# A change to a kernel

A Trainium2 kernel in raw Bass. Each change is traced through the code before it is run; then its result is given, and at the end why.

## The inputs

From the reference program:

~~~python
D_MODEL = 1024
BATCH = 1
SEQ = 512
DEPTH = 2
CHUNK = 64
HEAD_DIM = 64
CONV_WIDTH = 4
ROPE_THETA = 10000.0
EPS = 1e-6
N_BRANCH = 4
LRU_WIDTH = D_MODEL
LRU_BLOCKS = D_MODEL // HEAD_DIM
LRU_BLOCK = LRU_WIDTH // LRU_BLOCKS
LRU_C = 8.0
SSD_WIDTH = D_MODEL
SSD_HEAD_DIM = 64
SSD_HEADS = SSD_WIDTH // SSD_HEAD_DIM
SSD_GROUPS = 2
SSD_STATE = 128
SSD_CONV_CH = SSD_WIDTH + 2 * SSD_GROUPS * SSD_STATE
SWA_HEADS = D_MODEL // HEAD_DIM
SWA_KV_HEADS = 4
SWA_WIDTH = SWA_HEADS * HEAD_DIM
SWA_KV_WIDTH = SWA_KV_HEADS * HEAD_DIM
WINDOW = 128
WINDOW_CHUNKS = WINDOW // CHUNK
DIFF_HEADS = D_MODEL // (2 * HEAD_DIM)
DIFF_WIDTH = DIFF_HEADS * 2 * HEAD_DIM
Q_BLOCK = 128
IN_SIZES = (LRU_WIDTH, LRU_WIDTH,
            SSD_WIDTH, SSD_CONV_CH, SSD_HEADS,
            SWA_WIDTH, SWA_KV_WIDTH, SWA_KV_WIDTH, SWA_WIDTH,
            DIFF_WIDTH, DIFF_WIDTH, DIFF_WIDTH, DIFF_WIDTH,
            N_BRANCH * D_MODEL)
D_IN = sum(IN_SIZES)
~~~

The reference program's inputs, by name, type and shape:

~~~text
x: float32 [1, 512, 1024]
pre_norm_g: float32 [2, 1024]
w_in: float32 [2, 1024, 15376]
b_merge: float32 [2, 4096]
lru_conv_w: float32 [2, 4, 1024]
lru_conv_b: float32 [2, 1024]
lru_w_r: float32 [2, 16, 64, 64]
lru_b_r: float32 [2, 1024]
lru_w_i: float32 [2, 16, 64, 64]
lru_b_i: float32 [2, 1024]
lru_lambda: float32 [2, 1024]
ssd_conv_w: float32 [2, 4, 1536]
ssd_conv_b: float32 [2, 1536]
ssd_dt_bias: float32 [2, 16]
ssd_a_log: float32 [2, 16]
ssd_d: float32 [2, 16]
ssd_norm_g: float32 [2, 1024]
swa_sinks: float32 [2, 16]
diff_lq1: float32 [2, 64]
diff_lk1: float32 [2, 64]
diff_lq2: float32 [2, 64]
diff_lk2: float32 [2, 64]
diff_norm_g: float32 [2, 128]
w_branch: float32 [2, 4, 1024, 1024]
w_out: float32 [2, 1024, 1024]
post_norm_g: float32 [2, 1024]
~~~

## The kernel

This version passes the check below. Parts that the changes do not touch are left out, as marked.

~~~python
import math
from contextlib import ExitStack
import numpy as np
import concourse.bass as bass
from concourse import mybir
F32 = mybir.dt.float32
F16 = mybir.dt.float16
BF16 = mybir.dt.bfloat16
ACT = mybir.ActivationFunctionType
ALU = mybir.AluOpType
AX = mybir.AxisListType.X
P = 128
D = 1024
S = 512
L = 2
KT = D // P
ST = S // P
HD = 64
# ... lines 19 to 54 left out
SLOT = {(k, i): p for p, (k, i, _, _) in enumerate(PANELS)}
# ... lines 56 to 66 left out
DIFF0 = SLOT[("qd", 0)] + 5
DIFF_END = {DIFF0 + 4 * h + 5: h for h in range(4)}
# ... lines 69 to 76 left out
ROWS_OUT_AT = SUMS_IN + 5
ROWS_IN_AT = {SUMS_IN + 6: 0, SUMS_IN + 7: 1}
ROWS_IN_AT.update({SSD_SLOT[_q] + 3: _q + 2 for _q in range(6)})
# ... lines 80 to 86 stand in the diff
    "load0": 624, "lru_a2": 8, "lru_beta": 4, "lru_bw": 8, "lru_gates": 8, "lru_par": 1, "lru_v": 8, "lru_vv": 8,
    "lru_w": 8, "lru_ww": 8, "lru_y": 8, "m_acc": 24, "m_hi": 8, "m_lo": 8, "out_sq": 8, "pool_chain": 8,
    "post_in": 16, "pre_ss": 4, "rope_dma": 832, "rope_done": 13, "rope_hi": 26, "rope_lo": 26, "rope_sin": 13,
    "rope_stack": 576, "rows_in": 16, "second_in": 16, "sp_exp": 1, "sp_in": 1, "ssd_T": 8, "ssd_exp": 8, "ssd_g": 8,
    "ssd_mt": 8, "ssd_norm": 2, "ssd_out": 8, "ssd_read": 8, "ssd_ss": 2, "ssd_st": 6, "ssd_fall": 8, "ssd_x": 8,
    "ssd_y": 8, "step_in": 16, "sw_T": 16, "sw_Ta": 16, "sw_e": 16, "sw_m": 16, "sw_n": 16, "sw_o": 16, "sw_s": 16,
    "sw_vE": 3, "sw_y": 16, "tile_done": 160, "wbd_in": 64, "wbd_zero": 1, "x_new": 4, "xn_T": 16, "xn_ready": 4,
    "xt_done": 10, "xt_read": 10, "y_hi": 32, "y_lo": 32, "yb_hi": 8, "yb_lo": 8,
}
ENTERED_BY_PARTS = {"xn_T", "h_hi", "h_lo"}
# ... lines 97 to 104 stand in the diff
        return 8, 9
    if p in SSD_SLOT:
        return 11, 14
# ... lines 108 to 131 left out
K_ID, K_TRI, K_ONES, K_COS, K_SIN = 0, 128, 256, 384, 896
# ... lines 133 to 137 left out
def program(nc, x, w_in, w_branch, w_out, w_r, w_i, cols_a, cols_b, rows, post_g, consts, out):
    ctx = ExitStack()
    with ctx:
# ... lines 141 to 146 left out
        X = sb("X", [P, 11264])
        Y = sb("Y", [P, 8416])
# ... lines 149 to 152 left out
        K = sb("K", [P, K_KEPT])
# ... lines 154 to 161 left out
        PS = ctx.enter_context(nc.psum_tensor("PS", [P, 8, 512], F32))
        ident, tri, ones = (K[:, a:a + P] for a in (K_ID, K_TRI, K_ONES))
# ... lines 164 to 190 left out
        vD = [X[:, 6144 + 1024 * b:7168 + 1024 * b].bitcast(F16).rearrange("p (h c n) -> p h c n", h=2, c=ST) for b in range(2)]
# ... lines 192 to 195 left out
        qC = [Y[:, 3072 + 1024 * b:4096 + 1024 * b].bitcast(F16).rearrange("p (u c t n) -> p t u c n", u=2, c=8, t=2) for b in range(2)]
        qC_chunks = [Y[:, 3072 + 1024 * b:4096 + 1024 * b].bitcast(F16).rearrange("p (u c n) -> p u c n", u=2, c=8) for b in range(2)]
        gC = [Y[:, 5120 + 1024 * b:6144 + 1024 * b].rearrange("p (u s) -> p u s", u=2) for b in range(2)]
        wbd = Y[:, 3072:5120].rearrange("p (t r n) -> p t r n", t=8, r=2)
        dtw = Y[:, 2048:2176].rearrange("p (k n) -> p k n", k=KT)
        dtws = Y[:, 2176:2304].bitcast(F16).rearrange("p (h k n) -> p h k n", h=2, k=KT)
        seg = [Y[:, 3072:4096].rearrange("p (j l) -> p j l", j=8), M[:, 6:8, :].rearrange("p u (j l) -> p (u j) l", j=4)]
        est = Y[:, 4096:5120].rearrange("p (j l) -> p j l", j=8)
        xdt, xw, state, yt = (Y[:, 5120 + 512 * i:5632 + 512 * i].rearrange("p (j n) -> p j n", j=8) for i in range(4))
        gm = Y[:, 7168:7296]
        dtv, dta, cs, ecs, dend, cdec = (Y[:, 7296 + 64 * i:7360 + 64 * i].rearrange("p (c j) -> p c j", c=ST) for i in range(6))
        spw = Y[:, 7680:8400].rearrange("p (i n) -> p i n", n=72)
        ea = Y[:, 8400:8416]
# ... lines 209 to 216 stand in the diff
        pg = Y[:, 0:1024]
        Mseq = M[:, :, :].rearrange("p a b -> p (a b)").rearrange("p (s n) -> p s n", s=ST)
        rowsA, rowsB = X[0:A_N, 8192:8192 + P], X[0:B_N, 8192 + P:8192 + 2 * P]
        wo = X[:, 0:8192].bitcast(F16).rearrange("p (h k n) -> p h k n", h=2, k=KT)
# ... lines 221 to 227 left out
        drin = small[:, 48:52].rearrange("p (e t) -> p e t", e=2)
# ... lines 229 to 241 left out
        names = ["cols_in", "first_in", "step_in", "second_in", "rows_in", "first_turned", "first_cols", "first_hi",
# ... lines 243 to 245 left out
                 "cs_ready", "dec_ready", "lru_par", "conv_first", "lru_gates", "lru_a", "lru_v", "lru_w", "lru_a2",
                 "lru_vv", "lru_ww", "lru_beta", "lru_bw", "lru_y", "y_hi", "y_lo", "conv_tanh", "conv_silu",
# ... lines 248 to 259 stand in the diff
            if p < OUT0:
                return wsp[:, p % NB, h]
# ... lines 262 to 291 left out
        def start_tensor(pe, layer):
            pe.wait_ge(s["cols_in"], at("cols_in", 32, layer))
            pe.transpose(PS[:, 4, 0:A_N], rowsA, ident[0:A_N, 0:A_N])
            pe.transpose(PS[:, 5, 0:B_N], rowsB, ident[0:B_N, 0:B_N]).then_inc(s["first_turned"], 1)
# ... lines 296 to 329 left out
        def turned_lo(dve, layer, last):
            for k in range(KT):
                dve.wait_ge(s["h_hi"], at("h_hi", KT * last + k + 1, layer))
                tokens = late if last else early
                dve.scalar_tensor_tensor(out=hT[:, 1, k, tokens], in0=turned_at(k, last), scalar=colA[:, A_G + k:A_G + k + 1],
                                         in1=hT[:, 0, k, tokens], op0=ALU.mult, op1=ALU.subtract).then_inc(s["h_lo"], 1)
# ... lines 336 to 338 left out
        def _(sp):
# ... lines 340 to 348 left out
            sp.dma_start(Y[:, 0:K_N - K_KEPT], consts[:, K_KEPT:K_N]).then_inc(s["masks_in"], 16)
            sp.dma_start(K[:, K_COS:K_KEPT], consts[:, K_COS:K_KEPT]).then_inc(s["tables_in"], 16)
            def one_layer(layer, nxt):
# ... lines 352 to 363 left out
                def load_rows_of_sums(q):
# ... lines 365 to 369 left out
                        sp.wait_ge(s["lru_y"], at("lru_y", 8, layer))
                    if q >= 2:
# ... lines 372 to 377 stand in the diff
                        sp.wait_ge(s["cs_rows"], at("cs_rows", 1, layer))
                        sp.dma_start(sums[layer], csT).then_inc(s["rows_out"], 16)
                    if p in ROWS_IN_AT:
                        load_rows_of_sums(ROWS_IN_AT[p])
                    if p >= 4 and PANELS[p - 4][0] in ROTATED:
# ... lines 383 to 385 left out
                        for t, (own, other) in enumerate(((slice(0, HD), slice(HD, P)), (slice(HD, P), slice(0, HD)))):
# ... lines 387 to 389 left out
                                moves = ((kD[i % 2][other, t], kD[i % 2][own, t]), (kloD[i % 2][other, t], kloD[i % 2][own, t]))
                            else:
# ... lines 392 to 397 stand in the diff
                            sp.wait_ge(s["rope_done"], at("rope_done", rope_index(p - 2), layer))
                        for a, b in ((0, 32), (32, 0), (64, 96), (96, 64)):
# ... lines 400 to 416 left out
        def _(pe):
            pe.wait_ge(s["consts_in"], 16)
            start_tensor(pe, 0)
            def one_layer(layer, nxt):
                def mm(o, a, b, start, stop):
                    return pe.matmul(o, a, b, start=start, stop=stop, skip_group_check=True)
# ... lines 423 to 499 left out
                def before(p):
# ... lines 501 to 514 left out
                    if SWA0 < p <= SWA0 + 8:
                        for e in range(2):
                            n = 2 * (p - 1 - SWA0) + e
                            pe.wait_ge(s["sw_n"], at("sw_n", n + 1, layer))
                            if n >= 2:
                                pe.wait_ge(s["sw_y"], at("sw_y", n - 1, layer))
# ... lines 521 to 549 left out
                    if DIFF0 <= p < DIFF0 + 16:
                        for e in range(2):
                            n = 2 * (p - DIFF0) + e
                            h2, u, i = n // 8, (n // 4) % 2, n % 4
                            if n % 8 == 0:
                                pe.wait_ge(s["rope_stack"], at("rope_stack", stacked_after(6 + 2 * h2), layer))
# ... lines 556 to 562 stand in the diff
                                o = PS[:, 4 + 2 * e + t, 0:(i + 1) * P]
                                q, keys = qD[h2 % 2][:, t, u, i * P:i * P + P], slice(0, (i + 1) * P)
                                mm(o, q, kD[h2 % 2][:, t, u, keys], True, False)
                                mm(o, q, kloD[h2 % 2][:, t, u, keys], False, False)
                                last = mm(o[:, i * P + HD:i * P + P], maskQ, maskK[:, P + HD:PW], False, True)
                            last.then_inc(s["df_s"], 1)
                def between(p):
# ... lines 570 to 586 left out
                    if p in SSD_SLOT:
# ... lines 588 to 593 left out
                        if c > 0:
                            pe.wait_ge(s["ssd_st"], at("ssd_st", 3 * g + c, layer))
                            last = mm(PS[:, 6, :], CT[:, g, c * P:c * P + P], state.rearrange("p j n -> p (j n)"), True, True)
# ... lines 597 to 609 stand in the diff
                            n = 2 * (p - 1 - SWA0) + e
                            j, i = divmod(n, 4)
                            if n == 0:
                                pe.wait_ge(s["sw_vE"], at("sw_vE", 3, layer))
                            pe.wait_ge(s["sw_Ta"], at("sw_Ta", n + 1, layer))
                            for c in range(2):
                                keys = (vC if c else vE)[:, i, HD * j:HD * j + HD]
                                for t in range(2):
                                    o = PS[HD * t:HD * t + HD, 5 + 2 * e, 0:PW].rearrange("p (u n) -> p u n", u=2)[:, :, HD * c:HD * c + HD]
                                    last = mm(o, keys, sPT[:, e, 2 * c:2 * c + 2, HD * t:HD * t + HD], True, True)
                            last.then_inc(s["sw_o"], 1)
# ... lines 621 to 634 left out
                def middle(p):
                    if p in TURN_OF:
                        i = TURN_OF[p]
                        for u in range(2):
                            n = [8, 0, 2, 4, 6].index(i) * 2 + u
                            pe.wait_ge(s["conv_silu"], at("conv_silu", conv_tiles(SLOT[("conv", i)]) - 8 + 1 + u, layer))
                            if n == 0:
                                pe.wait_ge(s["dec_ready"], at("dec_ready", 1, layer))
# ... lines 643 to 648 left out
                            for q in range(ST):
                                last = pe.transpose(PS[:, 5 + 2 * u, q * P:q * P + P], src[:, q * P:q * P + P], ident)
                            last.then_inc(s["xt_done"], 1)
                    if p in SSD_END:
# ... lines 653 to 655 left out
                        for t in range(4):
                            for c in range(ST):
                                last = pe.transpose(PS[:, 4 + t, c * P:c * P + P], z[g][:, c, t * P:t * P + P], ident)
                            last.then_inc(s["ssd_T"], 1)
                def values(p):
                    if DIFF0 < p <= DIFF0 + 16:
# ... lines 662 to 678 stand in the diff
                        h2 = DIFF_END[p]
                        pe.wait_ge(s["df_n"], at("df_n", h2 + 1, layer))
                        for u in range(2):
                            wait_bank(2 * p + 2 + u)
                            for i in range(4):
                                last = pe.transpose(PS[:, (2 * p + 2 + u) % 4, P * i:P * i + P], dO[:, 4 * u + i, :], ident)
                            last.then_inc(s["df_nT"], 1)
# ... lines 686 to 694 left out
                def turn_last(k):
# ... lines 696 to 698 left out
                    pe.transpose(turned_at(k, 1), Mseq[:, 3, k * P:k * P + P], ident).then_inc(s["xn_T"], 1)
# ... lines 700 to 777 left out
        def _(act):
# ... lines 779 to 800 left out
            def one_layer(layer, nxt):
                def link(ins):
                    chain[0] += 1
                    ins.then_inc(s["act_chain"], 1)
                    act.wait_ge(s["act_chain"], chain[0])
# ... lines 806 to 812 left out
                def copy(o, i, scale=1.0):
                    return act.activation(o, i, ACT.Copy, scale=scale)
                def evacuate(p, u):
# ... lines 816 to 843 left out
                    elif kind in ROTATED:
# ... lines 845 to 849 left out
                        copy(rraw[:, u, :], bank, IWS if kind in ("kc", "kd") else IWS / 8).then_inc(s["act_free"], 1)
                    elif kind == "vd":
                        if i >= 2:
                            act.wait_ge(s["df_o"], at("df_o", 8 * (i - 1), layer))
                        copy(vD[i % 2][:, 0, 2 * u:2 * u + 2, :].rearrange("p c n -> p (c n)"), bank, IWS).then_inc(s["vd_hi"], 1)
                    elif kind == "vc":
                        copy(vC[:, 2 * u:2 * u + 2, :].rearrange("p c n -> p (c n)"), bank, IWS).then_inc(s["act_free"], 1)
                    elif kind == "out":
                        square = 3072 + S * (2 * i + u)
                        act.activation(Y[:, square:square + S], bank, ACT.Square, accum_out=part[:, i, u:u + 1]).then_inc(s["out_sq"], 1)
# ... lines 860 to 872 left out
                def exponentials(p):
                    if DIFF0 <= p < DIFF0 + 16:
                        for e in range(2):
# ... lines 876 to 881 stand in the diff
                            act.activation(dsum[:, e], dsum[:, e], ACT.Copy, scale=1.0 / PV_SCALE).then_inc(s["df_e"], 1)
                def local_turned(p):
                    if SWA0 < p <= SWA0 + 8:
                        for e in range(2):
                            n = 2 * (p - 1 - SWA0) + e
                            act.wait_ge(s["sw_T"], at("sw_T", n + 1, layer))
                            if n >= 2:
                                act.wait_ge(s["sw_o"], at("sw_o", n - 1, layer))
                            copy(sPT[:, e].rearrange("p g n -> p (g n)"), PS[:, 5 + 2 * e, :]).then_inc(s["sw_Ta"], 1)
                def before(p):
                    if p in SCAN_SLOT:
                        for u in range(2):
                            t = 2 * SCAN_SLOT[p] + u
                            act.wait_ge(s["lru_y"], at("lru_y", t + 1, layer))
                            copy(Y_HI[0][:, t, :], hbuf[:, u, :]).then_inc(s["y_hi"], 1)
# ... lines 897 to 926 left out
                def between(p):
# ... lines 928 to 938 left out
                    if p == MIXES_IN:
                        act.wait_ge(s["lam_e"], at("lam_e", 1, layer))
                        act.activation(lsum, lsum, ACT.Exp).then_inc(s["lam_e"], 1)
                    if p == SUMS_IN:
                        act.wait_ge(s["cs_done"], at("cs_done", 1, layer))
                        act.wait_ge(s["cs_ready"], at("cs_ready", 1, layer))
                        act.activation(ecs.rearrange("p c j -> p (c j)"), PS[:, 5, 0:64], ACT.Exp)
# ... lines 946 to 959 stand in the diff
                        for u in range(2):
                            act.wait_ge(s["df_y"], at("df_y", 2 * h2 + u + 1, layer))
                            if h2 == 0 and u == 0:
                                act.wait_ge(s["tile_done"], at("tile_done", 2 * (SLOT[("br", 7)] + 1), layer))
                            copy(Y_HI[1][:, 2 * h2 + u, :], dy[:, u, :]).then_inc(s["y_hi"], 1)
                    if p in TURN_OF:
                        i = TURN_OF[p]
                        for u in range(2):
# ... lines 968 to 970 left out
                            if i == 8:
                                copy(Bseq[:, :, P * u:P * u + P], src).then_inc(s["xt_read"], 1)
                            else:
                                t = (i + u) % 4
                                copy(xs[i // 4][:, :, P * t:P * t + P], src, 0.5).then_inc(s["xt_read"], 1)
                    if p in SSD_END:
                        g = SSD_END[p]
                        for t in range(4):
# ... lines 979 to 984 stand in the diff
                    if DIFF0 < p <= DIFF0 + 16:
                        for e in range(2):
                            n = 2 * (p - 1 - DIFF0) + e
                            act.wait_ge(s["df_o"], at("df_o", n + 1, layer))
                            copy(dO[:, n % 8, :], PS[:, 5 + 2 * e, 0:P], 1.0 / PV_SCALE)
                            if n >= 2:
                                act.wait_ge(s["df_or"], at("df_or", n - 1, layer))
                            act.activation(dsq[:, e], PS[:, 5 + 2 * e, 0:P], ACT.Square, scale=1.0 / PV_SCALE, accum_out=dss[:, (n // 8) % 2, n % 8:n % 8 + 1])\
                                .then_inc(s["df_or"], 1)
                    if p > 0 and PANELS[p - 1][0] in ROTATED:
                        rotated_hi(p)
                def head_root(p):
                    if p + 1 in DIFF_END:
                        h2 = DIFF_END[p + 1]
                        act.wait_ge(s["df_or"], at("df_or", 8 * h2 + 8, layer))
                        act.activation(dss[:, h2 % 2], dss[:, h2 % 2], ACT.Sqrt, scale=1.0 / P, bias=eps).then_inc(s["df_sq"], 1)
                        act.activation(small[:, 100:101], eps, ACT.Exp)
                def rotated_hi(p):
# ... lines 1003 to 1006 left out
                    if kind in ("qd", "kd") and i >= 2:
                        act.wait_ge(s["df_s"], at("df_s", 8 * (i - 1), layer))
# ... lines 1009 to 1011 left out
                    for t in range(2):
                        copy(dst[HD * t:HD * t + HD, t], by_chunks(kind, rcos[HD * t:HD * t + HD])).then_inc(s["rope_hi"], 1)
# ... lines 1014 to 1022 left out
                def after(p):
# ... lines 1024 to 1027 left out
                    if SWA0 < p <= SWA0 + 8:
                        for e in range(2):
                            n = 2 * (p - 1 - SWA0) + e
                            j, i = divmod(n, 4)
                            act.wait_ge(s["sw_y"], at("sw_y", n + 1, layer))
                            if n == 0:
                                act.wait_ge(s["tile_done"], at("tile_done", 2 * (SLOT[("br", 3)] + 1), layer))
                            copy(Y_HI[0][:, 2 * j:2 * j + 2, i * P:i * P + P], sy[:, e]).then_inc(s["y_hi"], 1)
                    if PANELS[p][0] == "br" and PANELS[p][1] >= 12:
                        i = PANELS[p][1] - 12
                        for u in range(2):
# ... lines 1039 to 1041 left out
                            copy(Y_HI[0][:, 2 * i + u, :], M[:, 2 * i + u, :], 1.0 / P).then_inc(s["m_hi"], 1)
                for p in range(NP):
                    decays(p)
                    exponentials(p)
                    local_turned(p)
                    if p > 0:
# ... lines 1048 to 1053 stand in the diff
                        for n in splits_in(p):
                            split_hi(n)
                    value_out(p)
# ... lines 1057 to 1082 left out
        def _(dve):
# ... lines 1084 to 1095 left out
            for k in range(KT):
                dve.wait_ge(s["whole_hi"], k + 1)
                dve.scalar_tensor_tensor(out=hT[:, 1, k, :], in0=whole_at(k), scalar=colA[:, A_G + k:A_G + k + 1],
                                         in1=hT[:, 0, k, :], op0=ALU.mult, op1=ALU.subtract).then_inc(s["whole_lo"], 1)
# ... lines 1100 to 1104 left out
            dve.tensor_copy(masks[:, :], Y[:, 0:3 * P]).then_inc(s["tables_cast"], 1)
            chain = [0]
            def one_layer(layer, nxt):
                def link(ins):
                    chain[0] += 1
                    ins.then_inc(s["dve_chain"], 1)
                    dve.wait_ge(s["dve_chain"], chain[0])
                def stt(o, a, c, b, op0, op1):
                    return dve.scalar_tensor_tensor(out=o, in0=a, scalar=c, in1=b, op0=op0, op1=op1)
                def tt(o, a, b, op):
                    return dve.tensor_tensor(o, a, b, op)
                def split_lo(n):
                    p = LOADS[n]
                    dve.wait_ge(s["hi_done"], at("hi_done", n, layer))
                    stt(split_part(p, 1), stage[:, n % NS], WS, split_part(p, 0), ALU.mult, ALU.subtract).then_inc(s["lo_done"], 1)
                def convolve(u, bank, taps, col, step):
# ... lines 1121 to 1123 left out
                    stt(cbuf[:, u, 3:S], bank[:, 0:S - 3], taps[:, col:col + 1], cbuf[:, u, 3:S], ALU.mult, ALU.add).then_inc(s["dve_free"], 1)
                def evacuate(p, u):
# ... lines 1126 to 1128 left out
                    if kind in ("ga", "z", "gc", "gd"):
# ... lines 1130 to 1135 left out
                        else:
                            if kind == "gc" and i >= 2 and u == 0:
                                dve.wait_ge(s["sw_y"], at("sw_y", 4 * (i - 1), layer))
                            dst, g, b = (gC if kind == "gc" else gD)[i % 2][:, u, :], G[:, u], bank
                        stt(dst, g, 1.0, b, ALU.add, ALU.mult).then_inc(s["dve_free"], 1)
# ... lines 1141 to 1147 left out
                    elif kind == "vd":
                        dve.wait_ge(s["vd_hi"], at("vd_hi", 2 * i + u + 1, layer))
                        hi, lo = (vD[i % 2][:, h, 2 * u:2 * u + 2, :].rearrange("p c n -> p (c n)") for h in range(2))
                        stt(lo, bank, IWS, hi, ALU.mult, ALU.subtract).then_inc(s["dve_free"], 1)
                    elif kind == "br":
# ... lines 1153 to 1161 left out
                        stt(dst, G[:, u], 1.0, bank, ALU.add, ALU.mult).then_inc(s["dve_free"], 1)
# ... lines 1163 to 1188 left out
                def scores_in(p):
# ... lines 1190 to 1201 left out
                    if DIFF0 <= p < DIFF0 + 16:
                        for e in range(2):
                            n = 2 * (p - DIFF0) + e
                            nk = (n % 4 + 1) * P
                            dve.wait_ge(s["df_s"], at("df_s", n + 1, layer))
                            dve.tensor_reduce(dm[:, e], PS[:, 4 + 2 * e:6 + 2 * e, 0:nk], AX, ALU.max, negate=True).then_inc(s["df_m"], 1)
                def decays(p):
                    if p in SSD_SLOT:
# ... lines 1210 to 1213 left out
                        tt(est, est, gm.unsqueeze(1).to_broadcast([P, 8, P]), ALU.mult).then_inc(s["ssd_mt"], 1)
                    if p in SSD_END:
# ... lines 1216 to 1219 left out
                        tt(z[g], z[g], grin.unsqueeze(2).to_broadcast([P, ST, S]), ALU.mult).then_inc(s["ssd_norm"], 1)
                def before(p):
                    if p > 0 and PANELS[p - 1][0] == "ga":
                        j = PANELS[p - 1][1]
                        for u in range(2):
                            t = 2 * j + u
                            dve.wait_ge(s["lru_a2"], at("lru_a2", t + 1, layer))
                            stt(vbuf[:, u, :], rbuf[:, u, :], 1.0, vbuf[:, u, :], ALU.add, ALU.mult).then_inc(s["lru_vv"], 1)
                            dve.wait_ge(s["lru_w"], at("lru_w", t + 1, layer))
                            stt(wbuf[:, u, :], wbuf[:, u, :], 1.0, cbuf[:, u, :], ALU.add, ALU.mult).then_inc(s["lru_ww"], 1)
                        dve.wait_ge(s["lru_ww"], at("lru_ww", 2 * j + 2, layer))
                    if p > 0 and PANELS[p - 1][0] == "conv":
                        i = PANELS[p - 1][1]
                        for u in range(2):
# ... lines 1234 to 1239 left out
                            else:
                                if n >= 6:
                                    dve.wait_ge(s["xt_done"], at("xt_done", n - 3, layer))
                                stt(wbuf[:, u, :], rbuf[:, u, :], 1.0, cbuf[:, u, :], ALU.add, ALU.mult).then_inc(s["conv_silu"], 1)
                    if SWA0 <= p < SWA0 + 8:
                        for e in range(2):
                            n = 2 * (p - SWA0) + e
                            dve.wait_ge(s["sw_e"], at("sw_e", n + 1, layer))
                            link(tt(srin[:, e], ssum[:, e], sd[:, e], ALU.add))
                            link(dve.reciprocal(srin[:, e], srin[:, e]))
                            tt(sE[:, e], sE[:, e], srin[:, e].unsqueeze(2).to_broadcast([P, 4, P]), ALU.mult)\
                                .then_inc(s["sw_n"], 1)
                    if DIFF0 <= p < DIFF0 + 16:
                        for e in range(2):
                            n = 2 * (p - DIFF0) + e
                            nk = (n % 4 + 1) * P
# ... lines 1256 to 1265 stand in the diff
                            n = 2 * (p - 1 - SWA0) + e
                            j, i = divmod(n, 4)
                            dve.wait_ge(s["sw_o"], at("sw_o", n + 1, layer))
# ... lines 1269 to 1272 left out
                            stt(sy[:, e], PS[:, 5 + 2 * e, 0:PW].rearrange("p (u n) -> p u n", u=2), 1.0 / P,
                                gC[j % 2][:, :, i * P:i * P + P], ALU.mult, ALU.mult).then_inc(s["sw_y"], 1)
                def scans(p):
                    if p in SCAN_SLOT:
                        for u in range(2):
# ... lines 1278 to 1282 left out
                            stt(hbuf[:, u, :], hbuf[:, u, :], 1.0 / 256, gbuf[:, u, :], ALU.mult, ALU.mult).then_inc(s["lru_y"], 1)
                def between(p):
                    if p == 0:
# ... lines 1286 to 1293 left out
                        stt(dta, dtv, -1.0, ea.unsqueeze(1).to_broadcast([P, ST, 16]), ALU.mult, ALU.mult).then_inc(s["dta_ready"], 1)
# ... lines 1295 to 1297 left out
                    if p == MIXES_IN:
# ... lines 1299 to 1303 left out
                        dve.tensor_reduce(lsum, prod, AX, ALU.add).then_inc(s["lam_e"], 1)
                        dve.wait_ge(s["lam_e"], at("lam_e", 2, layer))
# ... lines 1306 to 1318 left out
                    if p in SSD_SLOT:
# ... lines 1320 to 1332 left out
                        tt(yf, yf, PS[:, 4, :], ALU.add).then_inc(s["ssd_read"], 1)
# ... lines 1334 to 1336 left out
                        tt(z[g][:, c, :], z[g][:, c, :], yf, ALU.mult).then_inc(s["ssd_y"], 1)
                def middle(p):
                    if p in SSD_END:
                        g = SSD_END[p]
                        for t in range(4):
                            f = 4 * g + t
                            dve.wait_ge(s["yb_hi"], at("yb_hi", f + 1, layer))
                            stt(Y_LO[1][:, f, :], PS[:, 4 + t, :], colB[:, B_NG + f:B_NG + f + 1], Y_HI[1][:, f, :], ALU.mult, ALU.subtract)\
                                .then_inc(s["yb_lo"], 1)
                    if p in DIFF_END:
                        h2 = DIFF_END[p]
                        for u in range(2):
                            dve.wait_ge(s["df_nT"], at("df_nT", 2 * h2 + u + 1, layer))
                            if h2 > 0:
                                dve.wait_ge(s["y_lo"], at("y_lo", 24 + 2 * h2 - 1 + u, layer))
                            stt(dy[:, u, :], PS[:, (2 * p + 2 + u) % 4, :], ng2, gD[h2 % 2][:, u, :], ALU.mult, ALU.mult).then_inc(s["df_y"], 1)
                    if not (DIFF0 <= p < DIFF0 + 16 or SWA0 <= p < SWA0 + 8):
                        rotated(p)
                def rotated(p):
                    if p > 0 and PANELS[p - 1][0] in ROTATED:
# ... lines 1357 to 1369 stand in the diff
                        dve.wait_ge(s["df_sq"], at("df_sq", h2 + 1, layer))
                        link(dve.reciprocal(drs, dss[:, h2 % 2]))
                        tt(dO, dO, drs.unsqueeze(2).to_broadcast([P, 8, P]), ALU.mult).then_inc(s["df_n"], 1)
                def after(p):
                    if PANELS[p][0] == "br" and PANELS[p][1] >= 12:
                        i = PANELS[p][1] - 12
                        for u in range(2):
                            dve.wait_ge(s["m_hi"], at("m_hi", 2 * i + u + 1, layer))
                            stt(Y_LO[0][:, 2 * i + u, :], M[:, 2 * i + u, :], 1.0 / P, Y_HI[0][:, 2 * i + u, :], ALU.mult, ALU.subtract)\
                                .then_inc(s["m_lo"], 1)
                for p in range(NP):
# ... lines 1381 to 1383 left out
                    attention = DIFF0 <= p < DIFF0 + 16 or SWA0 <= p < SWA0 + 8
# ... lines 1385 to 1390 left out
                        rotated(p)
                    local_gated(p)
# ... lines 1393 to 1398 stand in the diff
                        for n in splits_in(p):
# ... lines 1400 to 1406 stand in the diff
                    if p >= OUT0:
                        q = p - OUT0
# ... lines 1409 to 1412 left out
                        def gained(u):
                            half_q = slice(S * u, S * u + S)
                            tt(Mseq[:, q, half_q], PS[:, (2 * p + u) % 4], pg[:, half_q], ALU.mult).then_inc(s["dve_free"], 1)
# ... lines 1416 to 1418 left out
                        tt(ss[:, q:q + 1], part[:, q, 0:1], part[:, q, 1:2], ALU.add).then_inc(s["fin_sum"], 1)
# ... lines 1420 to 1428 left out
                        if nxt:
                            stt(xres[:, q, :], Mseq[:, q, :], rin[:, q:q + 1], xres[:, q, :], ALU.mult, ALU.add).then_inc(s["x_new"], 1)
# ... lines 1431 to 1443 left out
        def _(pool):
            def one_layer(layer, nxt):
                def tt(o, a, b, op):
                    return pool.tensor_tensor(o, a, b, op)
                def rope(p):
# ... lines 1449 to 1452 left out
                    tt(rswap, rswap, sinT.unsqueeze(1).to_broadcast([P, 2, S]), ALU.mult).then_inc(s["rope_sin"], 1)
                def rotated_lo(p):
# ... lines 1455 to 1460 left out
                    for t in range(2):
                        own = slice(HD * t, HD * t + HD)
                        dst = {"kc": kloC[own, t], "qc": rlo[own], "qd": rlo[own], "kd": kloD[i % 2][own, t]}[kind]
                        tt(by_chunks(kind, dst), by_chunks(kind, rcos[own]), hi[own, t], ALU.subtract).then_inc(s["rope_lo"], 1)
# ... lines 1465 to 1468 left out
                for p in range(NP):
                    if p > 0 and PANELS[p - 1][0] == "ga":
                        j = PANELS[p - 1][1]
                        pool.wait_ge(s["lru_beta"], at("lru_beta", j + 1, layer))
                        for u in range(2):
                            t = 2 * j + u
                            pool.wait_ge(s["lru_ww"], at("lru_ww", t + 1, layer))
                            tt(wbuf[:, u, :], wbuf[:, u, :], vbuf[:, u, :], ALU.mult).then_inc(s["lru_bw"], 1)
                    if p in SSD_SLOT:
# ... lines 1478 to 1482 left out
                        if c == 0:
                            pool.wait_ge(s["xt_read"], at("xt_read", 6 + 4 * g, layer))
                            pool.wait_ge(s["dec_ready"], at("dec_ready", 1, layer))
# ... lines 1486 to 1490 left out
                        tt(xdt, xv, head(dtv[:, c, hs]), ALU.mult).then_inc(s["pool_chain"], 1)
                        tt(yt, xv, head(rowp[:, R_D + 8 * g:R_D + 8 * g + 8]), ALU.mult)
                        pool.wait_ge(s["pool_chain"], at("pool_chain", q + 1, layer))
                        tt(xw, xdt, head(dend[:, c, hs]), ALU.mult).then_inc(s["ssd_x"], 1)
# ... lines 1495 to 1497 left out
                    if p in SCAN_SLOT:
                        for u in range(2):
                            t = 2 * SCAN_SLOT[p] + u
                            pool.wait_ge(s["y_hi"], at("y_hi", t + 1, layer))
                            tt(Y_LO[0][:, t, :], hbuf[:, u, :], Y_HI[0][:, t, :], ALU.subtract).then_inc(s["y_lo"], 1)
# ... lines 1503 to 1511 left out
                    if SWA0 < p <= SWA0 + 8:
                        for e in range(2):
# ... lines 1514 to 1516 left out
                            tt(Y_LO[0][:, 2 * j:2 * j + 2, i * P:i * P + P], sy[:, e], Y_HI[0][:, 2 * j:2 * j + 2, i * P:i * P + P],
                               ALU.subtract).then_inc(s["y_lo"], 1)
                    if p - 1 in DIFF_END:
                        h2 = DIFF_END[p - 1]
                        for u in range(2):
                            pool.wait_ge(s["y_hi"], at("y_hi", 24 + 2 * h2 + u + 1, layer))
# ... lines 1523 to 1579 left out
~~~

## The check

Each version is built for the chip and then run in the instruction-level simulator with its race detector on. The run must end, and the outputs must be finite and agree with the reference within bounds. A version can fail by a data race, a semaphore race, a deadlock, NaN or inf, wrong values, a read of memory that it has not written, or a refusal by the build. The simulator fills memory that was never written with NaN and refuses most reads of bytes that still belong to an earlier tile. The race detector takes semaphore waits and drains, with what follows from them, as order. Queue order serves between TensorE's matmuls and transposes, except in the row-tile case below; on another engine it does not order a compute instruction's write after an earlier compute instruction's read, whatever the distance. It also counts as data races, when nothing orders them, two engines on one PSUM bank and 32-partition quadrant, reads included; two matmuls from different row tiles of one tiling mode into one bank and quadrant; and two Pool instructions in which different Q7 cores both read or both write the same 16 partitions, the cores being counted from each operand's start partition. A wait on an engine's compute instruction covers its earlier compute instructions. Most reads of SBUF or PSUM bytes last written under another tensor's name are refused, padding included.

## Change 1, to the kernel above

~~~diff
--- before.py
+++ after.py
@@ -80,7 +80,7 @@
 MIXES_IN = SLOT[("ga", 2)]
 PER_LAYER = {
     "act_free": 60, "cols_in": 32, "conv_first": 20, "conv_silu": 12, "conv_tanh": 12, "cs_done": 1, "cs_ready": 1,
-    "dec_ready": 1, "df_T": 32, "df_Tl": 32, "vd_hi": 8, "df_Tr": 32, "df_a": 32, "df_e": 32, "df_m": 32, "df_n": 4, "df_nT": 8, "df_o": 32,
+    "dec_ready": 1, "df_lo": 32, "vd_hi": 8, "df_hi": 32, "df_turned0": 256, "df_turned1": 256, "df_a": 32, "df_e": 32, "df_m": 32, "df_n": 4, "df_nT": 8, "df_o": 32,
     "df_or": 32, "df_s": 32, "df_sq": 4, "df_y": 8, "dt_raw": 1, "cs_rows": 1, "rows_out": 16, "seg_in0": 64, "seg_in1": 64, "dta_ready": 1, "dve_free": 100,
     "fin_ss": 4, "fin_sum": 4, "first_cols": 2, "first_hi": 2, "first_in": 16, "first_lo": 2, "first_par": 3,
     "first_turned": 1, "gate_ready": 32, "h_hi": 16, "h_lo": 16, "hi_done": 79, "lam_e": 2, "lo_done": 79,
@@ -97,8 +97,6 @@
 def at(name, n, layer):
     return (layer - (name in ENTERED_BY_PARTS)) * PER_LAYER[name] + n
 def product_steps(p):
-    if DIFF0 <= p < DIFF0 + 16:
-        return 12, 15
     if PANELS[p][0] == "ga":
         return 8, 15
     if p in SSD_END:
@@ -209,8 +207,7 @@
         inter = Y[:, 7680:8192].rearrange("p (j n) -> p j n", j=8)
         csT = Y[0:HD, 7680:7808]
         dE = Y[:, 0:2048].rearrange("p (e t n) -> p e t n", e=2, t=2)
-        dA = Y[:, 2048:3072].rearrange("p (e n) -> p e n", e=2)
-        dPT = Y[:, 3072:4096].bitcast(F16).rearrange("p (e h n) -> p e h n", e=2, h=2)
+        dH, dPT = (Y[:, a:a + 1024].bitcast(F16).rearrange("p (e n) -> p e n", e=2) for a in (2048, 3072))
         dO = Y[:, 4096:5120].rearrange("p (n e) -> p n e", n=8)
         dy = Y[:, 5120:6144].rearrange("p (u s) -> p u s", u=2)
         dsq = Y[:, 8192:8320].bitcast(BF16).rearrange("p (e n) -> p e n", e=2)
@@ -248,12 +245,13 @@
                  "xt_done", "xt_read", "rope_dma", "rope_sin", "rope_done", "rope_hi", "rope_lo", "rope_stack",
                  "ssd_x", "ssd_g", "ssd_exp", "ssd_mt", "ssd_y", "ssd_read", "ssd_out", "ssd_st",
                  "ssd_ss", "ssd_norm", "ssd_T", "yb_hi", "yb_lo", "sw_vE", "sw_s", "sw_m", "sw_e", "sw_n", "sw_T",
-                 "sw_Ta", "sw_o", "sw_y", "lam_e", "df_s", "df_m", "df_e", "df_a", "df_T", "df_Tr", "df_Tl", "vd_hi", "df_o", "df_or",
+                 "sw_Ta", "sw_o", "sw_y", "lam_e", "df_s", "df_m", "df_e", "df_a", "df_hi", "df_lo", "df_turned0", "df_turned1", "vd_hi", "df_o", "df_or",
                  "df_sq", "df_n", "df_nT", "df_y", "m_acc", "m_hi", "m_lo", "out_sq", "fin_sum", "fin_ss", "x_new",
                  "pre_ss", "cs_rows", "rows_out", "seg_in0", "seg_in1", "ssd_fall"]
         s = {n: ctx.enter_context(nc.semaphore(n)) for n in kept + names}
         load = [s["load0"], s["load1"]]
         seg_in = [s["seg_in0"], s["seg_in1"]]
+        df_turned = [s["df_turned0"], s["df_turned1"]]
         x_in = [s["x_in0"], s["x_in1"], s["x_in2"], s["x_in3"]]
         early, late = slice(0, 3 * P), slice(3 * P, S)
         def split_part(p, h):
@@ -372,6 +370,16 @@
                         sp.wait_ge(s["ssd_exp"], at("ssd_exp", q - 1, layer))
                     row = 16 * c + 8 * g
                     sp.dma_start(seg[q % 2], sums[layer:layer + 1, row:row + 8, :].to_broadcast([P, 8, P])).then_inc(seg_in[q % 2], 16)
+                def turn_differences(p):
+                    for e in range(2):
+                        n = 2 * (p - DIFF0) + e
+                        halves = 2 * (n % 4 + 1) * P
+                        sp.wait_ge(s["df_hi"], at("df_hi", n + 1, layer))
+                        sp.wait_ge(s["df_lo"], at("df_lo", n + 1, layer))
+                        if n >= 2:
+                            sp.wait_ge(s["df_o"], at("df_o", n - 1, layer))
+                        sp.dma_start_transpose(dPT[:, e, 0:halves].rearrange("p (b n) -> p b n", n=P), dH[:, e, 0:halves])\
+                            .then_inc(df_turned[e], 16)
                 for p in range(2, NP):
                     load_panel(p)
                     if p == ROWS_OUT_AT:
@@ -392,6 +400,8 @@
                                 moves = (((qC if kind == "qc" else qD)[i % 2][other, t], by_chunks(kind, rlo[own])),)
                             for o, a in moves:
                                 sp.dma_start(o, a).then_inc(s["rope_stack"], 16)
+                    if DIFF0 <= p - 2 < DIFF0 + 16:
+                        turn_differences(p - 2)
                     if PANELS[p - 2][0] in ROTATED:
                         sp.wait_ge(s["act_free"], at("act_free", act_frees(2 * (p - 2) + 1), layer))
                         if rope_index(p - 2) > 0:
@@ -556,7 +566,7 @@
                             if n == 0:
                                 pe.wait_ge(s["sw_y"], at("sw_y", 16, layer))
                             if n >= 2:
-                                pe.wait_ge(s["df_Tl"], at("df_Tl", n - 1, layer))
+                                pe.wait_ge(s["df_e"], at("df_e", n - 1, layer))
                             if n >= 4:
                                 pe.wait_ge(s["df_or"], at("df_or", n - 3, layer))
                             for t in range(2):
@@ -597,13 +607,6 @@
                         if c < 3:
                             last = mm(PS[:, 5, :], Bseq[:, c, g * P:g * P + P], xw.rearrange("p j n -> p (j n)"), True, True)
                         last.then_inc(s["ssd_out"], 1)
-                    if DIFF0 <= p < DIFF0 + 16:
-                        for e in range(2):
-                            n = 2 * (p - DIFF0) + e
-                            pe.wait_ge(s["df_a"], at("df_a", n + 1, layer))
-                            for b in range(n % 4 + 1):
-                                last = pe.transpose(PS[:, 4 + 2 * e, P * b:P * b + P], dA[:, e, P * b:P * b + P], ident)
-                            last.then_inc(s["df_T"], 1)
                 def local_out(p):
                     if SWA0 < p <= SWA0 + 8:
                         for e in range(2):
@@ -662,17 +665,19 @@
                         for e in range(2):
                             n = 2 * (p - 1 - DIFF0) + e
                             h2, u, i = n // 8, (n // 4) % 2, n % 4
-                            pe.wait_ge(s["df_Tr"], at("df_Tr", n + 1, layer))
                             if n % 8 == 0:
                                 pe.wait_ge(s["dve_free"], at("dve_free", dve_frees(2 * SLOT[("vd", h2)] + 1), layer))
                             if n + 2 < 32:
                                 pe.wait_ge(s["df_e"], at("df_e", n + 3, layer))
-                            pe.wait_ge(s["df_Tl"], at("df_Tl", n + 1, layer))
+                            else:
+                                pe.wait_ge(s["df_or"], at("df_or", n - 1, layer))
+                            pe.wait_ge(df_turned[e], at("df_turned0", 16 * (n // 2 + 1), layer))
                             for b in range(i + 1):
-                                o, keys, chans = PS[:, 5 + 2 * e, 0:P], slice(P * b, P * b + P), slice(P * u, P * u + P)
-                                mm(o, dPT[:, e, 0, keys], vD[h2 % 2][:, 0, b, chans], b == 0, False)
-                                mm(o, dPT[:, e, 0, keys], vD[h2 % 2][:, 1, b, chans], False, False)
-                                last = mm(o, dPT[:, e, 1, keys], vD[h2 % 2][:, 0, b, chans], False, b == i)
+                                o, chans = PS[:, 5 + 2 * e, 0:P], slice(P * u, P * u + P)
+                                high, low = (dPT[:, e, P * k:P * k + P] for k in (b, b + i + 1))
+                                mm(o, high, vD[h2 % 2][:, 0, b, chans], b == 0, False)
+                                mm(o, high, vD[h2 % 2][:, 1, b, chans], False, False)
+                                last = mm(o, low, vD[h2 % 2][:, 0, b, chans], False, b == i)
                             last.then_inc(s["df_o"], 1)
                 def head_turned(p):
                     if p in DIFF_END:
@@ -876,6 +881,8 @@
                             n = 2 * (p - DIFF0) + e
                             nk = (n % 4 + 1) * P
                             act.wait_ge(s["df_m"], at("df_m", n + 1, layer))
+                            if n >= 2:
+                                act.wait_ge(s["df_lo"], at("df_lo", n - 1, layer))
                             act.activation(dE[:, e, 0, 0:nk], PS[:, 4 + 2 * e, 0:nk], ACT.Exp, bias=dm[:, e, 0:1], accum_out=dsum[:, e, 0:1])
                             link(act.activation(dE[:, e, 1, 0:nk], PS[:, 5 + 2 * e, 0:nk], ACT.Exp, bias=dm[:, e, 1:2],
                                                 accum_out=dsum[:, e, 1:2]))
@@ -946,14 +953,6 @@
                         link(act.activation(cdec.rearrange("p c j -> p (c j)"), PS[:, 6, 0:64], ACT.Exp))
                         act.activation(dend.rearrange("p c j -> p (c j)"), dend.rearrange("p c j -> p (c j)"), ACT.Exp)\
                             .then_inc(s["dec_ready"], 1)
-                    if DIFF0 <= p < DIFF0 + 16:
-                        for e in range(2):
-                            n = 2 * (p - DIFF0) + e
-                            nk = (n % 4 + 1) * P
-                            act.wait_ge(s["df_T"], at("df_T", n + 1, layer))
-                            if n >= 2:
-                                act.wait_ge(s["df_o"], at("df_o", n - 1, layer))
-                            copy(dPT[:, e, 0, 0:nk], PS[:, 4 + 2 * e, 0:nk]).then_inc(s["df_Tr"], 1)
                 def middle(p):
                     if p - 1 in DIFF_END:
                         h2 = DIFF_END[p - 1]
@@ -979,6 +978,15 @@
                             f = 4 * g + t
                             act.wait_ge(s["ssd_T"], at("ssd_T", f + 1, layer))
                             copy(Y_HI[1][:, f, :], PS[:, 4 + t, :], colB[:, B_NG + f:B_NG + f + 1]).then_inc(s["yb_hi"], 1)
+                def differences_hi(p):
+                    if DIFF0 <= p < DIFF0 + 16:
+                        for e in range(2):
+                            n = 2 * (p - DIFF0) + e
+                            nk = (n % 4 + 1) * P
+                            act.wait_ge(s["df_a"], at("df_a", n + 1, layer))
+                            if n >= 2:
+                                act.wait_ge(df_turned[e], at("df_turned0", 16 * (n // 2), layer))
+                            copy(dH[:, e, 0:nk], dE[:, e, 0, 0:nk]).then_inc(s["df_hi"], 1)
                 def value_out(p):
                     if p in DIFF_END:
                         act.wait_ge(s["df_nT"], at("df_nT", 2 * DIFF_END[p] + 2, layer))
@@ -1048,6 +1056,7 @@
                         for n in splits_in(p):
                             split_hi(n)
                     before(p)
+                    differences_hi(p)
                     evacuate(p, 0)
                     if p == 0:
                         evacuate(p, 1)
@@ -1256,10 +1265,8 @@
                             dve.wait_ge(s["df_e"], at("df_e", n + 1, layer))
                             link(dve.reciprocal(drin[:, e], dsum[:, e]))
                             link(tt(drin[:, e, 1:2], drin[:, e, 1:2], nlam, ALU.mult))
-                            if n >= 2:
-                                dve.wait_ge(s["df_T"], at("df_T", n - 1, layer))
-                            link(dve.tensor_scalar(dA[:, e, 0:nk], dE[:, e, 0, 0:nk], drin[:, e, 0:1], None, ALU.mult))
-                            stt(dA[:, e, 0:nk], dE[:, e, 1, 0:nk], drin[:, e, 1:2], dA[:, e, 0:nk], ALU.mult, ALU.add).then_inc(s["df_a"], 1)
+                            link(dve.tensor_scalar(dE[:, e, 0, 0:nk], dE[:, e, 0, 0:nk], drin[:, e, 0:1], None, ALU.mult))
+                            stt(dE[:, e, 0, 0:nk], dE[:, e, 1, 0:nk], drin[:, e, 1:2], dE[:, e, 0, 0:nk], ALU.mult, ALU.add).then_inc(s["df_a"], 1)
                 def local_gated(p):
                     if SWA0 < p <= SWA0 + 8:
                         for e in range(2):
@@ -1357,13 +1364,13 @@
                         n = rope_index(p - 1)
                         dve.wait_ge(s["rope_sin"], at("rope_sin", n + 1, layer))
                         tt(rcos, rcos, rswap, ALU.add).then_inc(s["rope_done"], 1)
-                def turned_low(p):
+                def differences_lo(p):
                     if DIFF0 <= p < DIFF0 + 16:
                         for e in range(2):
                             n = 2 * (p - DIFF0) + e
                             nk = (n % 4 + 1) * P
-                            dve.wait_ge(s["df_Tr"], at("df_Tr", n + 1, layer))
-                            tt(dPT[:, e, 1, 0:nk], PS[:, 4 + 2 * e, 0:nk], dPT[:, e, 0, 0:nk], ALU.subtract).then_inc(s["df_Tl"], 1)
+                            dve.wait_ge(s["df_hi"], at("df_hi", n + 1, layer))
+                            tt(dH[:, e, nk:2 * nk], dE[:, e, 0, 0:nk], dH[:, e, 0:nk], ALU.subtract).then_inc(s["df_lo"], 1)
                 def head_norm(p):
                     if p in DIFF_END:
                         h2 = DIFF_END[p]
@@ -1393,6 +1400,7 @@
                     if attention:
                         for n in splits_in(p):
                             split_lo(n)
+                    differences_lo(p)
                     evacuate(p, 0)
                     if p == 0:
                         evacuate(p, 1)
@@ -1400,7 +1408,6 @@
                             split_lo(n)
                     between(p)
                     middle(p)
-                    turned_low(p)
                     if p > 0:
                         evacuate(p, 1)
                     after(p)
~~~

### Trace

1. Hunks in order.
- PER_LAYER: drops df_T, df_Tl, df_Tr; adds df_lo 32, df_hi 32, df_turned0/1 256.
- product_steps: the DIFF case (12, 15) goes.
- Layout: dA becomes dH, F16 [P, e, 1024] at Y 2048:3072; dPT becomes [P, e, 1024] at Y 3072:4096.
- Semaphore names and the list df_turned.
- SP: new turn_differences, a `dma_start_transpose` dH to dPT, called with p-2.
- PE: the score wait df_Tl becomes df_e; the transposes into PS bank 4+2e go; values waits df_turned and df_or and reads high/low blocks.
- ACT: exponentials waits df_lo; the PSUM copy to dPT goes; differences_hi is added and called after before(p).
- DVE: normalises in place in dE; turned_low becomes differences_lo, called before evacuate(p, 0).

2. Counts. Each e sees n = e, e+2, ..., so 16 DMAs of 16 give 256, which matches PER_LAYER. PE waits 16·(n//2+1): n=0 gives 16, n=14 gives 128, n=31 gives 256 on df_turned1. ACT waits 16·(n//2): n=2 gives 16, the DMA of n=0. at("df_turned0") serves both semaphores since both constants are 256. Can two DMAs be in flight on one semaphore? DMA n waits df_hi n+1, and that ACT copy follows the wait for DMA n-2. It also waits df_o n-1, which follows PE's wait on DMA n-2. One DMA per semaphore at a time; df_hi and df_lo each have one incrementing engine, 32 times.

3. Shapes. nk = 128, 256, 384, 512; halves = 2·nk ≤ 1024, the size of dH[:, e]. The high part is 0:nk, the low part nk:2nk. Low block b has index i+1+b, as in `(b, b + i + 1)`; for i=3, b=3 it is block 7, columns 896:1024. Every byte the DMA reads is written in the same trip, under the tensor Y.

4. DMA legality. The Trainium skill, DMA: Bandwidth & Descriptors, asks for a transpose on SP or ACT, a 2-byte dtype, an SBUF destination, partitions in multiples of 16 and 32-byte alignment. SP, F16, 128 partitions are met. Offsets inside Y are 8192, 10240, 12288 and 14336 bytes, all multiples of 32; Y's base is set in lines left out. All new transposes are on SP, one stream. Whether the builder takes a 2-D source [128, halves] with a 3-D destination [128, b, 128] as a per-block transpose, the Trainium skill does not say. The DVE subtract has an F32 and an F16 input, both in SBUF from partition 0.

5. dE. ACT Exp of n writes it; DVE rewrites dE[:, e, 0] after `df_e` n+1; ACT copy reads after `df_a` n+1; DVE lo reads after `df_hi` n+1. Is Exp of n+2 ordered after these reads? `act.wait_ge(s["df_lo"], n - 1)` for n+2 is df_lo n+1, which follows df_hi n+1 and covers the earlier DVE reads of dE[:, e, 1], dsum and drin's use. The in-place stt follows a link. dm[:, e] is rewritten after df_s n+3, whose matmuls wait df_e n+1. Closed.

6. dH. ACT writes 0:nk of trip n after DMA n-2 is done. DVE writes nk:2nk after df_hi n+1, and so after the same DMA. DVE's read of dH in trip n-2 precedes df_lo n-1, which that DMA waited for. For n=0, 1 the bytes Y 2048:3072 were first written by DVE after df_e n+1; ACT now writes them after df_a n+1, which is later.

7. dPT. DMA n overwrites what values(n-2) read; `df_o` n-1 closes it, for n=2 with df_o 1 and for n=31 with df_o 30. For n=0, 1 the bytes 3072:4096 are qC[0]. The local-attention scores read them; `pe.wait_ge(s["sw_y"], 16)` stands before df_s 1, then df_m, df_e, df_a, df_hi, then the DMA. The SP writes to qC were waited for by those scores.

8. Bank 4+2e. It now holds only scores t=0: PE writes, DVE reduces, ACT Exp reads after df_m. Scores n wait df_e n-1, the end of Exp n-2, which follows df_m n-1. The removed waits (df_a on PE, df_T on ACT and DVE, df_Tr, df_Tl, df_o on ACT) guarded the transposed data there, dA and dPT, among others; their duties for dA and dPT are taken over in steps 5 to 7.

9. Bank 5+2e. It holds scores t=1 of n+2, then the values of n. values(n) waits df_e n+3, so Exp n+2 and reduce n+2 have finished. For n=30, 31 there is no such score; the bank holds values(n-2), read by value_out, and the new `df_or` n-1 wait (29, 30) closes it. For n<30, values(n-2) was read before scores n+2, which wait df_or (n+2)-3 = n-1. Scores n against values(n-4): df_or n-3, unchanged. Exp of n for n=30, 31 precedes values(n) through values(n-2)'s wait df_e n+1.

10. Deadlock. Let panel p be a DIFF panel with n = 2(p-DIFF0)+e. SP runs turn_differences(p) in iteration p+2, after `load_panel(p+2)`, so it blocks the rope swap DMAs of panel p and load_panel(p+3). Do the waits need those?
- df_hi n+1: ACT before evacuate(p, 0); needs df_a n+1 (DVE before(p)) and DMA n-2 (iteration p+1, earlier on SP).
- df_lo n+1: DVE, before evacuate(p, 0), after split_lo of panels whose loads are chosen by splits_in, which is left out; where panel p is in ROTATED, the rope lines of the same iteration already wait for act_free of panel p's evacuation, a later point than df_hi and a comparable one to df_lo.
- df_o n-1: PE values(p), which needs df_turned of n-2, df_e n+1 and dve_free of a vd panel evacuated earlier.
- DVE rotated(p) needs the swap of panel p-1, issued in iteration p+1; there SP first needs df_lo of panel p-1, df_hi of panel p-1 and values(p-1), none of which needs DVE's iteration p.
- ACT Exp of panel p waits df_lo of panel p-1, earlier on DVE than scores_in(p).
- PE values(p+1) waits the DMA of iteration p+2, which needs values(p) only from PE.
- values(30) waits df_or 29: value_out of panel DIFF0+15, which needs df_o 29 from the previous values call.
No cycle appears in the printed lines. The PE loop is left out, as is the default of product_steps that DIFF panels now take; it places between and middle among the products, and between no longer holds DIFF work. The last DMA is issued in iteration DIFF0+17 < DIFF_END's last panel DIFF0+17+1 ≤ NP.

11. Values. Before: normalise, transpose, split into F16 high and low. Now: normalise, split, transpose. The split is elementwise and commutes with the transpose, so the three matmuls per block see the same operands, with PV_SCALE unchanged. `start` is set at b == 0 only, as before.

12. Weighing. No race, semaphore fault or cycle follows from the printed lines. The riskiest new access is the DMA write to dPT over the previous matmul operands, closed by `sp.wait_ge(s["df_o"], at("df_o", n - 1, layer))`, with the bank 5+2e tail closed by the new df_or wait. The remaining doubt is the builder's handling of the blocked SBUF-to-SBUF transpose, then the unseen loop order. The version is expected to pass.

Verdict before the run: it passes the check (chance of passing: 62 in 100).

### Result

The version passed the check. It also gave the right result on a Trainium2 chip.

## Why change 1 passed

A near version failed with a data race:

~~~text
PsumBankConflict: PSUM bank conflict (core 0): PE WRITE(PS) and the earlier Activation READ(PS) both use PSUM bank 5, partitions 0-31, and nothing orders them: the earlier instruction is Activation instruction #701 and engine PE is only synchronized with Activation instructions through #697.
Prior Instruction I-14668 : ACT Activation wait:S[df_or]>=27 out=[dt.bfloat16@Y_set+16384:[[16832, 128], [1, 128]], dt.float32@small_set+121:[[141, 128], [1, 1]]] in=[dt.float32@PS_set+2560:[[4096, 128], [1, 128]], 0, 0.125, 0] func=ActivationFunctionType.Square  update:S[df_or]++1
[cut]
~~~

From that version to this one:

~~~diff
--- before.py
+++ after.py
@@ -670,4 +670,6 @@
                             if n + 2 < 32:
                                 pe.wait_ge(s["df_e"], at("df_e", n + 3, layer))
+                            else:
+                                pe.wait_ge(s["df_or"], at("df_or", n - 1, layer))
                             pe.wait_ge(df_turned[e], at("df_turned0", 16 * (n // 2 + 1), layer))
                             for b in range(i + 1):
~~~

The most exposed place is PSUM bank 5+2e on the last two trips. values(n) writes `PS[:, 5 + 2 * e, 0:P]`, which value_out of n-2 reads on ACT. For n < 30, `df_e` n+3 follows scores n+2, and those wait `df_or` n-1. For n = 30, 31 that wait is skipped.

Before the change, the wait on `df_Tr` n+1 likely covered the tail, as that ACT copy in `between` came after value_out of n-2; the loop lines are partly left out. The change removes it. The new `df_turned` wait reaches ACT only through `df_hi` n+1, and differences_hi(p) is issued before value_out(p), the call that reads values(n-2).

The line `pe.wait_ge(s["df_or"], at("df_or", n - 1, layer))` closes this, with 29 for n=30 and 30 for n=31.

The near version lacks it. The message names I-14668, the Square that waits `df_or>=27`, so its n is 28. It reads bank 5, so e=0. The PE write is likely values(30), the next writer of bank 5.

The rule comes from the Trainium skill, PSUM — Partial Sum Buffer: two engines on one bank and quadrant at once raise a collision error and corrupt reads. The message agrees. The near version on a chip: not run.

The trace in hindsight. The forecast was right. Step 9 decided it: it found that n=30, 31 have no later scores and that the new `df_or` wait (29, 30) closes the bank. One detail in step 10 is false: "DIFF_END's last panel DIFF0+17+1". That panel is DIFF0 + 4·3 + 5 = DIFF0+17, the same index as the last DMA's iteration, which therefore still lies inside the loop. Step 4 rested on the left-out base of Y and on the builder's handling of the blocked transpose; step 10 rested on the left-out PE loop, splits_in and the product_steps default. The check's pass and the right result on the chip settle these doubts for this kernel.

To carry over. When a change removes a stage and its waits from a pipeline that reuses a PSUM bank, check the last trips, where a guarded wait such as `if n + 2 < 32` drops out. The bank's previous reader on another engine must still be ordered before the next matmul there.
